# A change to a kernel

A Trainium2 kernel in raw Bass. Each change is traced through the code before it is run; then its result is given, and at the end why.

## The inputs

From the reference program:

~~~python
D_MODEL = 1024
BATCH = 1
SEQ = 256
DEPTH = 2
D_MIX = D_MODEL
HEAD_DIM = 64
RET_HEADS = 4
RET_WIDTH = RET_HEADS * HEAD_DIM
RET_CHUNK = 128
ROPE_BASE = 10000.0
NSA_HEADS = 8
NSA_KV_HEADS = 2
NSA_GROUP = NSA_HEADS // NSA_KV_HEADS
NSA_WIDTH = NSA_HEADS * HEAD_DIM
NSA_KV_WIDTH = NSA_KV_HEADS * HEAD_DIM
CMP_LEN = 32
CMP_STRIDE = 16
SEL_LEN = 64
N_SELECT = 16
WINDOW = 512
NSA_QBLOCK = 64
N_BRANCH = 3
FORCE_SCORE = 1.0e4
LRU_WIDTH = D_MIX - RET_WIDTH - NSA_WIDTH
LRU_BLOCKS = 4
LRU_BLOCK_DIM = LRU_WIDTH // LRU_BLOCKS
CONV_WIDTH = 4
LRU_C = 8.0
DEEPNORM_ALPHA = (2.0 * DEPTH) ** 0.25
DEEPNORM_BETA = (8.0 * DEPTH) ** -0.25
LN_EPS = 1e-5
IN_SIZES = (RET_WIDTH,) * 4 + (NSA_WIDTH,) + (NSA_KV_WIDTH,) * 6 + (NSA_WIDTH, NSA_HEADS * N_BRANCH, LRU_WIDTH, LRU_WIDTH)
D_IN = sum(IN_SIZES)
IN_SPLIT_POINTS = tuple(int(v) for v in np.cumsum(IN_SIZES)[:-1])
N_MIXERS = 2
DSW_GROUPS = ((128, 1), (512, 4), (2048, 16))
DSW_N_GROUPS = len(DSW_GROUPS)
def setup_inputs(seed=0):
    out = dict(first_inputs(seed))
    for name, value in second_inputs(seed + 1).items():
        if name != "x":
            out[name + "_2"] = value
    return out
def setup_inputs(seed=0):
    import zlib
    import numpy as np
    out = dict(_drawn_inputs(seed))
    spreads = {}
    factors = {'nsa_cmp_pos': 4.6,
     'lru_conv_b': 4.727,
     'lru_b_a': 8.0,
     'lru_b_x': 8.0,
     'norm_mix_2': 6.167,
     'norm_ffn_2': 3.516,
     'a_q_gain_2': 8.0,
     'a_k_gain_2': 8.0,
     'b_q_gain_2': 8.0,
     'b_k_gain_2': 8.0}
    for name, (base, spread) in spreads.items():
        noise = np.random.default_rng([zlib.crc32(name.encode()), seed]).standard_normal(out[name].shape)
        drawn = base * np.exp(spread * noise) if base else spread * noise
        out[name] = __import__('jax').numpy.asarray(drawn.astype(out[name].dtype))
    for name, factor in factors.items():
        out[name] = (out[name] * factor).astype(out[name].dtype)
    return out
~~~

## The kernel

This version passes the check below. Parts that the changes do not touch are left out, as marked.

~~~python
import math
from contextlib import ExitStack
import numpy as np
import concourse.bass as bass
from concourse import mybir
S = 256
TT = S // 128
D = 1024
KD = D // 128
HD = 64
LAYERS = 2
D_IN = 3352
D_FF = 4096
RET_HEADS, NSA_HEADS, NSA_GROUPS, DSW_GROUPS, DSW_HEADS, MOBA_HEADS = 4, 8, 2, 3, 8, 16
# ... lines 15 to 17 left out
COL = dict(rq=0, rk=256, rv=512, rg=768, nq=1024, nkc=1536, nvc=1664, nks=1792, nvs=1920,
           nkw=2048, nvw=2176, ng=2304, ngl=2816, lx=2840, lg=3096)
# ... lines 20 to 24 left out
    half = HD // 2
# ... lines 26 to 38 left out
    row = np.arange(128)
# ... lines 40 to 47 left out
    for kind, ok in enumerate([(dist >= 0) & (dist <= 128), (dist >= 0) & (dist % 4 == 0),
                               (dist >= 0) & (dist % 16 == 0), dist >= 0]):
# ... lines 50 to 55 left out
def build(nc, dram, out):
    F = mybir.dt.float32
# ... lines 58 to 63 left out
    FIRST = {}
    def add_blocks(name, w, row0, rows, col_list, form, use):
        FIRST.setdefault(name, len(BLOCKS))
        for c0, n in col_list:
# ... lines 68 to 97 left out
    X0, Y0, X1, Y1, DSW_U, DSW_Y, FFN0_U, MOBA_U, MOBA_Y, FFN1_U = range(10)
    LRU_CHUNK = [0, 1, 0, 1, 0, 0, 0, 0, 0, 0]
    ACT0 = [sum(ACTS[:i]) // 2 for i in range(11)]
# ... lines 101 to 107 stand in the diff
            return ctx.enter_context(nc.sbuf_tensor(name, shape, dt))
        def sem(name):
            return ctx.enter_context(nc.semaphore(name))
# ... lines 111 to 117 left out
        ident = sb("ident", [128, 128])
# ... lines 119 to 128 left out
        qk_gain = sb("qk_gain", [128, 2])
        conv_w = sb("conv_w", [128, LAYERS, 2, 4])
        lru_v = sb("lru_v", [128, LAYERS, 4, 2])
        lru_hb = sb("lru_hb", [128, LAYERS, 2, 2])
# ... lines 133 to 153 left out
        def cut(at, n, pattern=None, **sizes):
            v = area[:, at:at + n]
            return v.rearrange(pattern, **sizes) if pattern else v
        proj = cut(0, TT * 2840, "p (t n) -> p t n", t=TT)
        R = TT * 2840
# ... lines 159 to 162 left out
        lru_w = cut(R, 3584, "p (k c n) -> p k c n", k=7, c=2)
# ... lines 164 to 170 left out
        lru_T = cut(R, 1024, "p (c n) -> p c n", c=4)
# ... lines 172 to 190 left out
        qkv = cut(0, 9216, "p (t n) -> p t n", t=TT)
        sq = cut(9216, 1024, "p (t n) -> p t n", t=TT)
        stage = cut(10240, 3072, "p (s c n) -> p s c n", s=2, c=6)
# ... lines 194 to 198 left out
        ps = [ctx.enter_context(nc.psum_tensor(f"ps{i}", [128, 512], F)) for i in (0, 1)]
# ... lines 200 to 205 stand in the diff
        w_hi_done = sem("w_hi_done")
        w_lo_done = sem("w_lo_done")
        acc_ready = sem("acc_ready")
        acc_free = [sem("acc_free0"), sem("acc_free1")]
# ... lines 210 to 218 left out
        y_ready = sem("y_ready")
# ... lines 220 to 228 left out
        stg_ps = sem("stg_ps")
        stg_a = sem("stg_a")
        stg_d = sem("stg_d")
        rot_done = sem("rot_done")
        rs_ps = sem("rs_ps")
        rs_sb = sem("rs_sb")
# ... lines 235 to 253 left out
        t_ready = sem("t_ready")
        pt_a = sem("pt_a")
        pt_d = sem("pt_d")
        o_ready = sem("o_ready")
        o_free = sem("o_free")
        lru_x = sem("lru_x")
        lru_xc = sem("lru_xc")
        lru_z = sem("lru_z")
        lru_th = sem("lru_th")
# ... lines 263 to 270 left out
        qk_norm = sem("qk_norm")
# ... lines 272 to 277 left out
        dve_step = sem("dve_step")
# ... lines 279 to 284 stand in the diff
        for b, d in enumerate(BLOCKS):
            last_block[d["name"]] = b
        def blocks(name):
            return range(FIRST[name], last_block[name] + 1)
        def free_count(b):
            return sum(d["last"] for d in BLOCKS[:b])
        BIAS_BLOCK = 1
        def split_after(b, half):
            nxt = b + (AHEAD if half else AHEAD - 1)
            j = 1 - half
            return [CHUNK0[nxt] + j] if nxt < NB and j < BLOCKS[nxt]["kts"] // 4 else []
# ... lines 296 to 298 left out
        def _(sp):
# ... lines 300 to 306 left out
            for half in range(2):
                sp.wait_ge(acc_free[half], free_count(NB))
            sp.dma_start(out[0].rearrange("(t p) d -> p t d", p=128), x[:, :, :]).then_inc(out_done, 16)
            sp.wait_ge(out_done, 16)
        @block.gpsimd
# ... lines 312 to 318 stand in the diff
                for v in range(2):
# ... lines 320 to 336 left out
            with nc.allow_non_contiguous_dma(reason="vectors of one element per partition"):
# ... lines 338 to 364 left out
                                           dram[nm][l, n]).then_inc(small_in, 16)
# ... lines 366 to 372 stand in the diff
                for u in range(DSW_HEADS + MOBA_HEADS):
                    g = UNIT0[2] + u
# ... lines 375 to 391 left out
        def _(pe):
            def operand(b, k):
                name = BLOCKS[b]["name"]
                if name.startswith("down"):
                    pe.wait_ge(hl_done, HIDDEN0[int(name[-1])] + (BLOCKS[b]["act0"] + k) // 2 + 1)
# ... lines 397 to 403 stand in the diff
                for half in halves:
                    bank = ps[half]
                    if d["first"] and free_count(b):
# ... lines 407 to 413 stand in the diff
                            if half == 0 and k % 2 == 0:
# ... lines 415 to 426 left out
                            mm = pe.matmul(bank[:, 0:n], al, wh, start=False, stop=last)
                    else:
# ... lines 429 to 434 stand in the diff
# ... lines 435 to 438 left out
# ... lines 439 to 452 stand in the diff
# ... lines 453 to 460 left out
            def residual_acts(name, part):
                for t in range(TT):
                    pe.wait_ge(acc_free[t], free_count(last_block[name]) + part)
                    for i in (2 * part, 2 * part + 1):
                        for k in (0, 1):
                            mm = pe.transpose(act_bank[i][:, 128 * (2 * k + t):128 * (2 * k + t) + 128],
                                              x[:, t, 128 * (2 * i + k):128 * (2 * i + k) + 128], ident[:, :])
                        if t == TT - 1:
                            mm.then_inc(at_ps, 1)
            def normalized_acts(l):
                for t in range(TT):
                    pe.wait_ge(ln_norm, TT * l + t + 1)
                    for i in range(4):
                        for k in (0, 1):
                            mm = pe.transpose(act_bank[i][:, 128 * (2 * k + t):128 * (2 * k + t) + 128],
# ... lines 476 to 489 stand in the diff
                                          src[:, t, 128 * k:128 * k + 128], ident[:, :])
                    mm.then_inc(at_ps, 1)
# ... lines 492 to 521 left out
            def unit(ph, u, what):
# ... lines 523 to 542 left out
                if what == "scores":
                    if kind == "dsw":
# ... lines 545 to 548 left out
                        for g in range(3):
                            mm = pe.matmul(ps7[:, 128 * g:128 * g + 128], q[g][:, 0:128], k[g][:, 0:128], start=True, stop=True)
# ... lines 551 to 556 stand in the diff
                    mm.then_inc(s_ready, 1)
# ... lines 558 to 569 stand in the diff
                    quad = gu // 4
                    o = ps6 if kind == "dsw" else (ps7, ps6)[quad % 2]
                    if u % 4 == 0 and kind == "dsw":
                        pe.wait_ge(o_free, quad)
                    elif u % 4 == 0 and quad >= 2:
                        pe.wait_ge(o_free, quad - 1)
# ... lines 576 to 584 stand in the diff
                        pe.matmul(o[:, at + 64:at + 128], sl(g)[:, 0:128], v[g](0), start=g == 0, stop=False)
                        pe.matmul(o[:, at + 64:at + 128], sl(g)[:, 128:256], v[g](1), start=False, stop=g == parts - 1)
                    for g in range(parts):
                        mm = pe.matmul(o[:, at:at + 64], sl(g)[:, 256:384], v[g](0), start=g == 0, stop=g == parts - 1)
# ... lines 589 to 618 stand in the diff
                    unit(ph, u, "transposes")
# ... lines 620 to 643 stand in the diff
                    pe.wait_ge(acc_free[half], free_count(FIRST[f"in{l}"] + 3) + 1)
                for c in range(6):
                    if c >= 2:
                        pe.wait_ge((stg_a, stg_d)[c % 2], (s0 + c) // 2)
# ... lines 648 to 689 left out
            def hybrid(l):
# ... lines 691 to 703 left out
# ... lines 704 to 710 stand in the diff
                pe.wait_ge(small_in, SMALL)
                pe.wait_ge(lru_xc, 2 * l + 2)
                for half in range(2):
                    pe.wait_ge(acc_free[half], free_count(FIRST[f"out{l}"]))
# ... lines 715 to 718 left out
                mm.then_inc(lru_z, 1)
            pe.wait_ge(ident_in, 16)
# ... lines 721 to 742 stand in the diff
        @block.scalar
        def _(act):
# ... lines 745 to 784 left out
            def after_half(b, half):
                take(b, half)
                for c in split_after(b, half):
                    split_hi(c)
                if BLOCKS[b]["use"] == "relu2":
                    l = int(BLOCKS[b]["name"][-1])
                    hidden_hi(HIDDEN0[l] + 2 * (b - FIRST[BLOCKS[b]["name"]]) + half)
            def gemms(name, count=None, early=None):
                for b in blocks(name)[:count]:
                    for half in range(2):
                        after_half(b, half)
                        if early and b == last_block[name] and half == 0:
                            early()
                    if b == BIAS_BLOCK:
                        bias_vectors()
# ... lines 800 to 818 left out
            def normalized_hi(l):
# ... lines 820 to 825 left out
                for i in range(4):
                    act.wait_ge(at_ps, TRANS0[a] + i + 1)
                    for k in range(2):
                        kt = 2 * i + k
# ... lines 830 to 845 stand in the diff
                    if gu >= 16 and gu % 4 == 0:
                        act.wait_ge(o_free, gu // 4 - 3)
                    w1, w0 = S * parts, 128 * parts
                    dn = den[:, gu % 16, :]
                    act.activation(P[:, u % 2, 0:w1], P[:, u % 2, 0:w1], ACT.Exp, bias=ttr[:, u % 2, 1:2], scale=-1.0,
                                   accum_out=dn[:, 1:2])
                    act.activation(P[:, u % 2, w1:w1 + w0], P[:, u % 2, w1:w1 + w0], ACT.Exp, bias=ttr[:, u % 2, 0:1],
# ... lines 853 to 882 stand in the diff
                for c in (0, 2, 4):
                    act.wait_ge(stg_ps, STG0[l] + c + 1)
                    at, k = ((0, 2), None, (4, 2), None, (8, 1))[c]
                    act.activation(nT[:, at:at + k, :].rearrange("p c n -> p (c n)"), ps4[:, 0:S * k], ACT.Copy,
                                   scale=HD ** -0.5 if c == 0 else 1.0).then_inc(stg_a, 1)
            def hybrid(l):
# ... lines 889 to 902 left out
                for half in range(2):
                    act.wait_ge(acc_free[half], free_count(b + 1) + 1)
                act.activation(y[:, :, 0:256], proj[:, :, COL["rg"]:COL["rg"] + 256], ACT.Tanh, scale=0.5).then_inc(tanh_done, 1)
                act.wait_ge(cmp_t, l + 1)
# ... lines 907 to 925 stand in the diff
                act.activation(lru_w[:, 3, :, :].rearrange("p c n -> p (c n)"), nla, ACT.Exp, scale=-1.0)
                act.activation(lru_w[:, 4, :, :].rearrange("p c n -> p (c n)"), nla, ACT.Tanh).then_inc(lru_at, 1)
            def lru_root(l):
                act.wait_ge(lru_v2, l + 1)
                v2 = lru_w[:, 4, :, :].rearrange("p c n -> p (c n)")
                act.activation(v2, v2, ACT.Sqrt).then_inc(lru_m, 1)
            def lru_operand(l):
                act.wait_ge(lru_y, l + 1)
                act.wait_ge(acc_ready, 2 * last_block[f"in{l}"] + 2)
                act.activation(act_hi[:, 6:8, :].rearrange("p c n -> p (c n)"), lru_w[:, 5, :, :].rearrange("p c n -> p (c n)"), ACT.Copy).then_inc(at_hi, 1)
# ... lines 936 to 949 left out
            for l in range(LAYERS):
# ... lines 951 to 954 left out
# ... lines 955 to 961 stand in the diff
            acts_hi(FFN0_U, KD, gain=2)
            square_sums(1)
            gemms("up0")
# ... lines 965 to 971 stand in the diff
            acts_hi(FFN1_U, KD, gain=3)
# ... lines 973 to 976 left out
        def _(dve):
# ... lines 978 to 982 left out
            def spread(ap, dims):
                return bass.AP(ap.tensor, ap.offset, [ap.ap[0], *[list(d) for d in dims]])
            def split_lo(c):
                b, j = CHUNKS[c]
                n = BLOCKS[b]["n"]
                dve.wait_ge(w_hi_done, c + 1)
                hi = w_hi[:, b % AHEAD, 4 * j:4 * j + 4, 0:n]
                lo = w_lo[:, b % AHEAD, 4 * j:4 * j + 4, 0:n]
                dve.tensor_tensor(lo, w_raw[:, c % RAW, :, 0:n], hi.bitcast(F), ALU.subtract).then_inc(w_lo_done, 1)
# ... lines 992 to 1036 left out
            def after_half(b, half):
                take(b, half)
                for c in split_after(b, half):
                    split_lo(c)
                if BLOCKS[b]["use"] == "relu2":
                    l = int(BLOCKS[b]["name"][-1])
                    hidden_lo(HIDDEN0[l] + 2 * (b - FIRST[BLOCKS[b]["name"]]) + half)
            def gemms(name, count=None, early=None):
                for b in blocks(name)[:count]:
                    for half in range(2):
                        after_half(b, half)
                        if early and b == last_block[name] and half == 0:
                            early()
# ... lines 1050 to 1084 left out
            def rotate():
# ... lines 1086 to 1089 left out
                for e in range(2):
                    cos, sin = [spread(rope[:, i, 0, 0:1], [(half, 2), (0, 8), (1, half)]) for i in range(2)]
                    dve.tensor_tensor(part(rot, 0, e), part(proj, COL["rq"], e), cos, ALU.mult)
                    done(dve.tensor_tensor(part(rot_b, 0, e), part(proj, COL["rq"], 1 - e), sin, ALU.mult))
# ... lines 1094 to 1109 stand in the diff
                    if u >= 2:
                        dve.wait_ge(t_ready, PCH0[ph] + parts * (u - 1))
# ... lines 1112 to 1131 left out
                    dve.tensor_tensor_reduce(out=o0, in0=s0, in1=m0, scale=-1.0, scalar=3.0e38,
# ... lines 1133 to 1142 stand in the diff
                    sums = den[:, 4 * quad % 16:4 * quad % 16 + 4, :]
                    done(dve.reciprocal(rden[:, :, :], sums))
                    o = (ps6 if kind == "dsw" else (ps7, ps6)[quad % 2]).rearrange("p (h d) -> p h d", d=HD)
                    if kind == "nsa":
# ... lines 1147 to 1150 left out
                        dve.tensor_tensor(part, o, spread(rden[:, 0, 0:1], [(1, 8), (0, HD)]), ALU.mult).then_inc(o_free, 1)
# ... lines 1152 to 1189 stand in the diff
                    o = ps23[:, 512 * (h % 2):512 * (h % 2) + 384]
                    dve.tensor_tensor(ret_P[:, h, 0:S], o[:, 0:S], decay[:, h, :], ALU.mult)
                    dve.tensor_tensor(ret_P[:, h, S:384], o[:, S:384], decay[:, h, 0:128], ALU.mult).then_inc(rs_sb, 1)
# ... lines 1193 to 1271 left out
            def hybrid(l):
# ... lines 1273 to 1294 left out
                done(gate_silu(l, 0, 256, COL["rg"]))
# ... lines 1296 to 1310 stand in the diff
                xc = lru_w[:, 0]
# ... lines 1312 to 1320 left out
            def lru_gate(l):
                (xc, th_r, *_), (xf, _, ti, _, _, _, tg) = lru_views()
                dve.wait_ge(lru_th, l + 1)
                for c in range(2):
                    ins = dve.tensor_scalar(th_r[:, c, :], th_r[:, c, :], 1.0, lru_sp[:, 2 * l + c:2 * l + c + 1], ALU.add, ALU.mult)
                ins.then_inc(lru_nla, 1)
                dve.scalar_tensor_tensor(out=ti, in0=ti, scalar=1.0, in1=xf, op0=ALU.add, op1=ALU.mult)
                done(dve.scalar_tensor_tensor(out=tg, in0=tg, scalar=1.0, in1=lru_T[:, 2:4, :].rearrange("p c n -> p (c n)"), op0=ALU.add, op1=ALU.mult))
            def lru_square(l):
                _, (_, _, _, af, tf, rf, _) = lru_views()
                dve.wait_ge(lru_at, l + 1)
                done(dve.tensor_tensor(rf, af, af, ALU.mult))
                dve.scalar_tensor_tensor(out=tf, in0=rf, scalar=1.0, in1=tf, op0=ALU.add, op1=ALU.mult).then_inc(lru_v2, 1)
            def lru_scan(l, c):
                (_, _, _, a, t, res, _), (_, _, ti, _, tf, rf, tg) = lru_views()
                if c == 0:
                    dve.wait_ge(lru_m, l + 1)
                    done(dve.scalar_tensor_tensor(out=tf, in0=tf, scalar=0.5, in1=ti, op0=ALU.mult, op1=ALU.mult))
                done(dve.tensor_tensor_scan(res[:, c, :], a[:, c, :], t[:, c, :], 0.0, ALU.mult, ALU.add))
                if c == 1:
                    dve.scalar_tensor_tensor(out=rf, in0=rf, scalar=0.5, in1=tg, op0=ALU.mult, op1=ALU.mult).then_inc(lru_y, 1)
            def lru_operand(l):
                _, (_, _, _, _, _, rf, _) = lru_views()
                dve.wait_ge(at_hi, ACT0[2 * l + 1] + 1)
                dve.wait_ge(lru_y, l + 1)
                dve.tensor_tensor(act_lo[:, 6:8, :].rearrange("p c n -> p (c n)"), rf,
                                  act_hi[:, 6:8, :].rearrange("p c n -> p (c n)").bitcast(F), ALU.subtract).then_inc(at_lo, 1)
            def layer_norm(l):
                first, last = FIRST[f"out{l}"], last_block[f"out{l}"]
                dve.wait_ge(ln_in, 64 * (l + 1))
                if l:
# ... lines 1352 to 1361 stand in the diff
                    for tt, c in todo:
                        ins = dve.bn_stats(bn[:, tt, 6 * c:6 * c + 6], x[:, tt, 512 * c:512 * c + 512])
                    done(ins)
                    done(dve.bn_aggr(mv[:, t, :], bn[:, t, :]))
# ... lines 1366 to 1377 stand in the diff
                        kt = 2 * i + k
                        ins = dve.tensor_scalar(scaled[:, S * k:S * k + S], act_bank[i][:, S * k:S * k + S],
                                                gs[:, 0, kt:kt + 1], gs[:, 1, kt:kt + 1], ALU.mult, ALU.add)
                    done(ins)
# ... lines 1382 to 1387 stand in the diff
            def rms(i):
# ... lines 1389 to 1395 left out
            for l in range(LAYERS):
                hybrid(l)
                acts_lo((Y0, Y1)[l], 6)
# ... lines 1399 to 1405 stand in the diff
            acts_lo(FFN0_U, KD, gain=2)
            rms(1)
            gemms("up0")
# ... lines 1409 to 1415 stand in the diff
            acts_lo(FFN1_U, KD, gain=3)
# ... lines 1417 to 1432 left out
~~~

## The check

Each version is built for the chip and then run in the instruction-level simulator with its race detector on. The run must end, and the outputs must be finite and agree with the reference within bounds. A version can fail by a data race, a semaphore race, a deadlock, NaN or inf, wrong values, a read of memory that it has not written, or a refusal by the build. The simulator fills memory that was never written with NaN and refuses most reads of bytes that still belong to an earlier tile.

## Change 1, to the kernel above

~~~diff
--- before.py
+++ after.py
@@ -101,7 +101,13 @@
     TRANS0 = [sum(n // 2 - c for n, c in zip(ACTS[:i], LRU_CHUNK)) for i in range(10)]
     UNIT0 = [0, 16, 32, 40]
     PCH0 = [0, 16, 32, 56]
-    STG0 = [0, 8, 16, 40]
+    STG0 = [0, 8, 16, 32]
+    def emptied_by(ph, u, g):
+        if ph < 2:
+            return "a", 16 * ph + u + 1
+        if ph == 2:
+            return ("d", u + 1) if g == 1 else ("a", 32 + 2 * u + g // 2 + 1)
+        return ("a", 48 + u // 2 + 1) if u % 2 == 0 else ("d", 8 + u // 2 + 1)
     ctx = ExitStack()
     with ctx:
         def sb(name, shape, dt=F):
@@ -200,6 +206,7 @@
         ps23 = ctx.enter_context(nc.psum_tensor("ps23", [128, 1024], F))
         ps4, ps5, ps6, ps7 = [ctx.enter_context(nc.psum_tensor(f"ps{i}", [128, 512], F)) for i in (4, 5, 6, 7)]
         tr_bank = [ps4, ps5]
+        spare_bank = ps
         act_bank = [ps4, ps5, ps23[:, 0:512], ps23[:, 512:1024]]
         bias_vec = nc.dram_tensor("bias_vec", [4, 16, 384], F, kind="Internal").ap()
         w_arrived = [sem(f"w_arrived{i}") for i in range(RAW)]
@@ -279,6 +286,14 @@
         small_in = sem("small_in")
         NEEDS = {"in0": X0, "out0": Y0, "in1": X1, "out1": Y1, "dsw": DSW_U, "dswo": DSW_Y,
                  "up0": FFN0_U, "moba": MOBA_U, "mobao": MOBA_Y, "up1": FFN1_U}
+        def t_bank(ph, u, g):
+            return (ps4, ps5, ps[0])[g] if ph == 2 else tr_bank[u % 2]
+        def stage_plan(ph, p):
+            first = p < 2
+            b23 = (ps4, ps5) if first else (ps[0], ps[1])
+            if ph == 3:
+                return [(b23[c], [0], c) for c in range(2)]
+            return [(tr_bank[c], [0, 1], c) for c in range(2)] + [(b23[c], [2], c) for c in range(2)]
         AFTER = {"dswo": FFN0_U, "down0": MOBA_U, "mobao": FFN1_U}
         USED_BY = ["in0", "out0", "in1", "out1", "dsw", "dswo", "up0", "moba", "mobao", "up1"]
         last_block = {}
@@ -312,7 +327,7 @@
         def _(pool):
             def compression_operands(l):
                 if l:
-                    pool.wait_ge(y_ready, l)
+                    pool.wait_ge(y_ready, 2 * l)
                     pool.wait_ge(lru_y, l)
                 for v in range(2):
                     pool.dma_start(cw[:, v], dram["nsa_cmp_w"][l, v].rearrange("(m q) e -> q m e", q=128)).then_inc(cw_in, 16)
@@ -366,7 +381,7 @@
                 for l in range(LAYERS):
                     if l:
                         compression_operands(l)
-                    pool.wait_ge(y_ready, l + 1)
+                    pool.wait_ge(y_ready, 2 * l + 2)
                     for i, nm in enumerate(("ln_g", "ln_b")):
                         pool.dma_start(ln_v[:, i, :], dram[nm][l].partition_broadcast(128)).then_inc(ln_in, 16)
                         pool.dma_start(ln_f[:, i, :], dram[nm][l].rearrange("(c p) -> p c", p=128)).then_inc(ln_in, 16)
@@ -397,7 +412,7 @@
                 elif b == FIRST[name]:
                     a = NEEDS[name]
                     pe.wait_ge(at_lo, min(ACT0[a] + LRU_CHUNK[a] + k // 2 + 1, ACT0[a + 1]))
-            def gemm(b, halves=(0, 1), midway=None):
+            def gemm(b, halves=(0, 1), midway=None, at=4):
                 d = BLOCKS[b]
                 slot, n = b % AHEAD, d["n"]
                 hidden = d["name"].startswith("down")
@@ -407,7 +422,7 @@
                         pe.wait_ge(acc_free[half], free_count(b))
                     if d["form"] == "tok":
                         for k in range(d["kts"]):
-                            if half == 0 and k == 4 and midway:
+                            if half == 0 and k == at and midway:
                                 midway()
                             if half == 0 and k % 4 == 0:
                                 pe.wait_ge(w_lo_done, CHUNK0[b] + k // 4 + 1)
@@ -429,6 +444,8 @@
                         for f in (2 * half, 2 * half + 1):
                             o = bank[:, (f % 2) * S:(f % 2) * S + S]
                             cols = slice(128 * f, 128 * f + 128)
+                            if f == 3 and midway:
+                                midway()
                             for k in range(d["kts"]):
                                 if f == 0 and k % 4 == 0:
                                     pe.wait_ge(w_lo_done, CHUNK0[b] + k // 4 + 1)
@@ -439,14 +456,18 @@
                                 pe.matmul(o, wh, act_lo[:, k, :], start=False, stop=False)
                                 mm = pe.matmul(o, wl, act_hi[:, k, :], start=False, stop=k == d["kts"] - 1)
                     mm.then_inc(acc_ready, 1)
-            def gemms(name, count=None, midway=None):
+            def gemms(name, count=None, midway=None, at=4, between=None):
                 for b in blocks(name)[:count]:
-                    if name in AFTER and b == last_block[name]:
+                    if between and b == last_block[name]:
+                        gemm(b, [0])
+                        between()
+                        gemm(b, [1])
+                    elif name in AFTER and b == last_block[name]:
                         gemm(b, [0])
                         residual_acts(name, 0)
                         gemm(b, [1])
                     else:
-                        gemm(b, midway=midway if b == FIRST[name] else None)
+                        gemm(b, midway=midway if b == FIRST[name] else None, at=at)
                     if b == BIAS_BLOCK:
                         bias_vectors()
             def bias_vectors():
@@ -476,14 +497,14 @@
                                               x[:, t, 128 * (2 * i + k):128 * (2 * i + k) + 128], ident[:, :])
                         if t == TT - 1:
                             mm.then_inc(at_ps, 1)
-            def transpose_acts(a, src, kts):
+            def transpose_acts(a, src, kts, chunks=None):
                 if a == X0:
                     pe.wait_ge(x_in, 16)
-                elif a in (Y0, Y1):
-                    pe.wait_ge(y_ready, 1 + (a == Y1))
-                elif a in (DSW_Y, MOBA_Y):
-                    pe.wait_ge(o_free, {DSW_Y: UNIT0[2] + DSW_HEADS, MOBA_Y: UNIT0[3] + MOBA_HEADS}[a] // 4)
-                for i in range(kts // 2):
+                for i in range(kts // 2) if chunks is None else chunks:
+                    if a in (Y0, Y1):
+                        pe.wait_ge(y_ready, 2 * (a == Y1) + (2 if i == 2 else 1))
+                    if a in (DSW_Y, MOBA_Y):
+                        pe.wait_ge(o_free, UNIT0[2 if a == DSW_Y else 3] // 4 + i + 1)
                     for q in range(4):
                         k, t = 2 * i + q // 2, q % 2
                         mm = pe.transpose(act_bank[i][:, 128 * q:128 * q + 128],
@@ -551,6 +572,8 @@
                     else:
                         if u >= 2:
                             pe.wait_ge(ttr_done, gu - 1)
+                        elif kind == "nsa":
+                            pe.wait_ge(rs_sb, RET_HEADS * ph + 3 + u)
                         o = ps23[:, 512 * (u % 2):512 * (u % 2) + 384]
                         pe.matmul(o[:, 0:S], q[0][:, 128:256], k[0][:, :], start=True, stop=True)
                         mm = pe.matmul(o[:, S:384], q[0][:, 0:128], k[0][:, 0:128], start=True, stop=True)
@@ -558,12 +581,9 @@
                 if what == "transposes":
                     pe.wait_ge(p_ready, gu + 1)
                     for g in range(parts):
-                        c = PCH0[ph] + parts * u + g
-                        if g >= 2:
-                            pe.wait_ge((pt_a, pt_d)[c % 2], c // 2)
                         at = (S * g, S * g + 128, S * parts + 128 * g)
                         for i in range(3):
-                            mm = pe.transpose(tr_bank[c % 2][:, 128 * i:128 * i + 128],
+                            mm = pe.transpose(t_bank(ph, u, g)[:, 128 * i:128 * i + 128],
                                               P[:, u % 2, at[i]:at[i] + 128], ident[:, :])
                         mm.then_inc(t_ready, 1)
                 if what == "output":
@@ -576,9 +596,9 @@
                     if kind == "nsa" and u == 4:
                         pe.wait_ge(ro_used, ph + 1)
                     c = PCH0[ph] + parts * u
-                    for g in range(min(parts, 2)):
-                        last = c + g + (2 if g + 2 < parts else 0)
-                        pe.wait_ge((pt_a, pt_d)[last % 2], last // 2 + 1)
+                    for g in range(parts):
+                        engine, n = emptied_by(ph, u, g)
+                        pe.wait_ge({"a": pt_a, "d": pt_d}[engine], n)
                     sl = lambda g: PT[:, (c - PCH0[ph] + g) % slots, :]
                     at = 128 * (u % 4)
                     for g in range(parts):
@@ -589,30 +609,34 @@
                     if u % 4 == 3:
                         mm.then_inc(o_ready, 1)
             def stage_pair(ph, p):
-                parts = 3 if ph == 2 else 1
-                for g in range(parts):
-                    for c in range(2):
-                        if g:
-                            s = STG0[ph] + 2 * parts * p + 2 * (g - 1) + c
-                            pe.wait_ge((stg_a, stg_d)[c], s // 2 + 1)
+                plan = stage_plan(ph, p)
+                for i, (bank, gs, c) in enumerate(plan):
+                    if p < 2 and i >= 2:
+                        s = STG0[ph] + len(plan) * p + i - 2
+                        pe.wait_ge((stg_a, stg_d)[c], s // 2 + 1)
+                    for j, g in enumerate(gs):
                         c0 = 512 * (3 * c + g) + 128 * p if ph == 2 else 1024 * c + 128 * p
                         for t in range(2):
-                            mm = pe.transpose(tr_bank[c][:, 128 * t:128 * t + 128],
-                                              qkv[:, t, c0:c0 + 128], ident[:, :])
-                        mm.then_inc(stg_ps, 1)
+                            at = S * j + 128 * t
+                            mm = pe.transpose(bank[:, at:at + 128], qkv[:, t, c0:c0 + 128], ident[:, :])
+                    mm.then_inc(stg_ps, 1)
             def staged(ph, p):
-                s = STG0[ph] + 2 * (3 if ph == 2 else 1) * (p + 1)
+                s = STG0[ph] + len(stage_plan(ph, p)) * (p + 1)
                 pe.wait_ge(stg_a, s // 2)
                 pe.wait_ge(stg_d, s // 2)
-            def attention(ph, units, hooks={}):
-                pairs = units // 2 if ph >= 2 else 0
-                if pairs:
+            def attention_start(ph):
+                if ph >= 2:
                     stage_pair(ph, 0)
                     staged(ph, 0)
                 unit(ph, 0, "scores")
                 unit(ph, 1, "scores")
-                if pairs:
+                if ph >= 2:
                     stage_pair(ph, 1)
+            def attention(ph, units, hooks={}):
+                pairs = units // 2 if ph >= 2 else 0
+                if ph >= 2:
+                    for half in range(2):
+                        pe.wait_ge(acc_free[half], free_count(FIRST[("dswo", "mobao")[ph - 2]]))
                 for u in range(units):
                     if pairs and u % 2 == 0 and u // 2 + 1 < pairs:
                         staged(ph, u // 2 + 1)
@@ -620,24 +644,14 @@
                     if u + 2 < units:
                         unit(ph, u + 2, "scores")
                     if pairs and u % 2 and (u + 3) // 2 < pairs:
-                        c = PCH0[ph] + u
-                        pe.wait_ge((pt_a, pt_d)[c % 2], c // 2 + 1)
+                        if ph == 2:
+                            for g in range(3):
+                                engine, n = emptied_by(ph, u, g)
+                                pe.wait_ge({"a": pt_a, "d": pt_d}[engine], n)
                         stage_pair(ph, (u + 3) // 2)
                     unit(ph, u, "output")
                     if u in hooks:
                         hooks[u]()
-            def dsw_attention(ph, units):
-                stage_pair(ph, 0)
-                staged(ph, 0)
-                unit(ph, 0, "scores")
-                for u in range(units):
-                    if u + 1 < units:
-                        if (u + 1) % 2 == 0:
-                            stage_pair(ph, (u + 1) // 2)
-                            staged(ph, (u + 1) // 2)
-                        unit(ph, u + 1, "scores")
-                    unit(ph, u, "transposes")
-                    unit(ph, u, "output")
             def nsa_transposes(l):
                 s0 = STG0[l]
                 for half in range(2):
@@ -704,7 +718,7 @@
                 gemm(b + 2, [0])
                 compressed_output(l)
                 retention_scores(l, (2, 3))
-                gemm(b + 2, [1])
+                gemm(b + 2, [1], midway=lambda: attention_start(l))
                 retention_output(l)
                 attention(l, 16, {6: lambda: lru(l)})
             def lru(l):
@@ -721,22 +735,23 @@
             transpose_acts(X0, x, KD)
             for l in range(LAYERS):
                 hybrid(l)
-                transpose_acts((Y0, Y1)[l], y, 6)
-                gemms(f"out{l}")
+                transpose_acts((Y0, Y1)[l], y, 6, (0, 1))
+                gemms(f"out{l}", midway=lambda: transpose_acts((Y0, Y1)[l], y, 6, (2,)))
                 normalized_acts(l)
-            gemms("dsw")
-            pe.wait_ge(qk_norm, 6)
-            dsw_attention(2, DSW_HEADS)
-            transpose_acts(DSW_Y, y, 4)
-            gemms("dswo")
+            def start(ph):
+                pe.wait_ge(qk_norm, (6, 10)[ph - 2])
+                attention_start(ph)
+            gemms("dsw", between=lambda: start(2))
+            attention(2, DSW_HEADS)
+            transpose_acts(DSW_Y, y, 4, (0,))
+            gemms("dswo", midway=lambda: transpose_acts(DSW_Y, y, 4, (1,)), at=2)
             residual_acts("dswo", 1)
             gemms("up0")
             gemms("down0")
-            gemms("moba", midway=lambda: residual_acts("down0", 1))
-            pe.wait_ge(qk_norm, 10)
+            gemms("moba", midway=lambda: residual_acts("down0", 1), between=lambda: start(3))
             attention(3, MOBA_HEADS)
-            transpose_acts(MOBA_Y, y, KD)
-            gemms("mobao")
+            transpose_acts(MOBA_Y, y, KD, (0, 1, 2))
+            gemms("mobao", midway=lambda: transpose_acts(MOBA_Y, y, KD, (3,)))
             residual_acts("mobao", 1)
             gemms("up1")
             gemms("down1")
@@ -830,16 +845,19 @@
                         ins = act.activation(act_hi[:, kt, :], act_bank[i][:, S * k:S * k + S], ACT.Identity,
                                              bias=gs[:, 1, kt:kt + 1], scale=gs[:, 0, kt:kt + 1])
                     ins.then_inc(at_hi, 1)
-            def units(ph, n, hooks={}):
+            def units(ph, n, hooks={}, start=False):
                 kind = ("nsa", "nsa", "dsw", "moba")[ph]
                 parts = 3 if kind == "dsw" else 1
                 P, PT, slots = (nsa_P, nsa_PT, 2) if kind == "nsa" else (big_P, big_PT, 4)
                 def staged(p):
-                    for g in range(parts):
-                        s = STG0[ph] + 2 * parts * p + 2 * g
-                        act.wait_ge(stg_ps, s + 1)
-                        act.activation(stage[:, p % 2, 2 * g, :], ps4[:, 0:S], ACT.Copy,
-                                       scale=qk_gain[:, ph - 2:ph - 1]).then_inc(stg_a, 1)
+                    plan = stage_plan(ph, p)
+                    for i, (bank, gs, c) in enumerate(plan):
+                        if c == 0:
+                            act.wait_ge(stg_ps, STG0[ph] + len(plan) * p + i + 1)
+                            g = gs[0]
+                            act.activation(stage[:, p % 2, 2 * g:2 * g + 2 * len(gs):2, :],
+                                           bank[:, 0:S * len(gs)].rearrange("p (g n) -> p g n", n=S), ACT.Copy,
+                                           scale=qk_gain[:, ph - 2:ph - 1]).then_inc(stg_a, 1)
                 def softmax(u):
                     gu = UNIT0[ph] + u
                     act.wait_ge(ttr_done, gu + 1)
@@ -853,30 +871,23 @@
                                    scale=-1.0, accum_out=dn[:, 0:1]).then_inc(p_ready, 1)
                 def transposed(u):
                     for g in range(parts):
-                        c = PCH0[ph] + parts * u + g
-                        if c % 2 == 0:
-                            act.wait_ge(t_ready, c + 1)
-                            act.activation(PT[:, (c - PCH0[ph]) % slots, :], ps4[:, 0:384], ACT.Copy).then_inc(pt_a, 1)
-                if ph >= 2:
-                    staged(0)
-                softmax(0)
-                if parts == 1:
+                        if emptied_by(ph, u, g)[0] == "a":
+                            act.wait_ge(t_ready, PCH0[ph] + parts * u + g + 1)
+                            act.activation(PT[:, (parts * u + g) % slots, :], t_bank(ph, u, g)[:, 0:384], ACT.Copy).then_inc(pt_a, 1)
+                if start:
+                    if ph >= 2:
+                        staged(0)
+                    softmax(0)
                     if ph >= 2:
                         staged(1)
                     softmax(1)
+                    return
                 for u in range(n):
-                    if parts == 1:
-                        transposed(u)
-                        if ph >= 2 and u % 2 and u + 3 < n:
-                            staged((u + 3) // 2)
-                        if u + 2 < n:
-                            softmax(u + 2)
-                    else:
-                        if (u + 1) % 2 == 0 and u + 1 < n:
-                            staged((u + 1) // 2)
-                        transposed(u)
-                        if u + 1 < n:
-                            softmax(u + 1)
+                    transposed(u)
+                    if ph >= 2 and u % 2 and u + 3 < n:
+                        staged((u + 3) // 2)
+                    if u + 2 < n:
+                        softmax(u + 2)
                     if u in hooks:
                         hooks[u]()
             def nsa_transposed(l):
@@ -907,19 +918,21 @@
                 act.activation(cmp_PT, ps4[:, 0:256], ACT.Copy).then_inc(cmp_pt, 1)
                 act.wait_ge(cmp_blk, 2 * l + 2)
                 after_half(b + 2, 0)
+                units(l, 16, start=True)
                 if l == 0:
                     act.wait_ge(lam_abs, 1)
                     act.activation(lam_exp[:, :], lam_exp[:, :], ACT.Exp, scale=-1.0).then_inc(lam_e, 1)
                 after_half(b + 2, 1)
-                units(l, 16, {6: lambda: lru_gates(l), 8: lambda: lru_decay(l), 10: lambda: lru_root(l),
-                              13: lambda: lru_operand(l)})
-            def lru_gates(l):
-                act.wait_ge(lru_z, l + 1)
-                for c in range(2):
-                    act.activation(lru_w[:, 1, c, :], ps[0][:, S * c:S * c + S], ACT.Tanh, bias=lru_hb[:, l, 0, c:c + 1], scale=0.5)
-                for c in range(2):
-                    act.activation(lru_w[:, 2, c, :], ps[1][:, S * c:S * c + S], ACT.Tanh, bias=lru_hb[:, l, 1, c:c + 1], scale=0.5)
-                act.activation(lru_w[:, 6, :, :].rearrange("p c n -> p (c n)"), lru_T[:, 2:4, :].rearrange("p c n -> p (c n)"), ACT.Tanh, scale=0.5).then_inc(lru_th, 1)
+                units(l, 16, {**{6 + i: (lambda i=i: lru_gates(l, i)) for i in range(3)}, 10: lambda: lru_decay(l),
+                              12: lambda: lru_root(l), 15: lambda: lru_operand(l)})
+            def lru_gates(l, step):
+                if step < 2:
+                    act.wait_ge(lru_z, l + 1)
+                    for c in range(2):
+                        act.activation(lru_w[:, 1 + step, c, :], ps[step][:, S * c:S * c + S], ACT.Tanh,
+                                       bias=lru_hb[:, l, step, c:c + 1], scale=0.5)
+                else:
+                    act.activation(lru_w[:, 6, :, :].rearrange("p c n -> p (c n)"), lru_T[:, 2:4, :].rearrange("p c n -> p (c n)"), ACT.Tanh, scale=0.5).then_inc(lru_th, 1)
             def lru_decay(l):
                 act.wait_ge(lru_nla, l + 1)
                 nla = lru_w[:, 1, :, :].rearrange("p c n -> p (c n)")
@@ -955,7 +968,7 @@
                 if l == 0:
                     act.wait_ge(x_new, 1)
             square_sums(0)
-            gemms("dsw")
+            gemms("dsw", early=lambda: units(2, DSW_HEADS, start=True))
             units(2, DSW_HEADS)
             acts_hi(DSW_Y, 4)
             gemms("dswo")
@@ -965,7 +978,7 @@
             gemms("down0", early=lambda: acts_hi(MOBA_U, KD, 1, (0, 1), False))
             acts_hi(MOBA_U, KD, 1, (2, 3), False)
             square_sums(2)
-            gemms("moba")
+            gemms("moba", early=lambda: units(3, MOBA_HEADS, start=True))
             units(3, MOBA_HEADS)
             acts_hi(MOBA_Y, KD)
             gemms("mobao")
@@ -1094,16 +1107,19 @@
                 for e in range(2):
                     ins = dve.tensor_tensor(part(rot, 0, e), part(rot, 0, e), part(rot_b, 0, e), (ALU.subtract, ALU.add)[e])
                 ins.then_inc(rot_done, 1)
-            def units(ph, n, hooks={}):
+            def units(ph, n, hooks={}, start=False):
                 kind = ("nsa", "nsa", "dsw", "moba")[ph]
                 parts = 3 if kind == "dsw" else 1
                 P, PT, slots = (nsa_P, nsa_PT, 2) if kind == "nsa" else (big_P, big_PT, 4)
                 w1 = S * parts
                 def staged(p):
-                    for g in range(parts):
-                        s = STG0[ph] + 2 * parts * p + 2 * g + 1
-                        dve.wait_ge(stg_ps, s + 1)
-                        dve.tensor_copy(stage[:, p % 2, 2 * g + 1, :], ps5[:, 0:S]).then_inc(stg_d, 1)
+                    plan = stage_plan(ph, p)
+                    for i, (bank, gs, c) in enumerate(plan):
+                        if c == 1:
+                            dve.wait_ge(stg_ps, STG0[ph] + len(plan) * p + i + 1)
+                            g = gs[0]
+                            dve.tensor_copy(stage[:, p % 2, 2 * g + 1:2 * g + 2 * len(gs):2, :],
+                                            bank[:, 0:S * len(gs)].rearrange("p (g n) -> p g n", n=S)).then_inc(stg_d, 1)
                 def logits(u):
                     gu = UNIT0[ph] + u
                     dve.wait_ge(s_ready, gu + 1)
@@ -1133,10 +1149,9 @@
                                              op0=ALU.add, op1=ALU.min, accum_out=ttr[:, u % 2, 0:1]).then_inc(ttr_done, 1)
                 def transposed(u):
                     for g in range(parts):
-                        c = PCH0[ph] + parts * u + g
-                        if c % 2 == 1:
-                            dve.wait_ge(t_ready, c + 1)
-                            dve.tensor_copy(PT[:, (c - PCH0[ph]) % slots, :], ps5[:, 0:384]).then_inc(pt_d, 1)
+                        if emptied_by(ph, u, g)[0] == "d":
+                            dve.wait_ge(t_ready, PCH0[ph] + parts * u + g + 1)
+                            dve.tensor_copy(PT[:, (parts * u + g) % slots, :], t_bank(ph, u, g)[:, 0:384]).then_inc(pt_d, 1)
                 def quad_output(u0):
                     quad = (UNIT0[ph] + u0) // 4
                     dve.wait_ge(o_ready, quad + 1)
@@ -1152,38 +1167,32 @@
                         dve.wait_ge(o_free, quad + 1)
                         yv = spread(y[:, 0, 256 + HD * h:257 + HD * h], [(HD, 4), (D, 2), (1, HD)])
                         done(dve.tensor_tensor(yv, yv, part.rearrange("p (h t) d -> p h t d", t=2), ALU.add))
+                        if br:
+                            gated = spread(proj[:, 0, COL["ng"] + HD * h:COL["ng"] + HD * h + 1], [(HD, 4), (2840, 2), (1, HD)])
+                            dve.tensor_tensor(yv, yv, gated, ALU.mult).then_inc(y_ready, 1)
                     else:
                         yv = spread(y[:, 0, HD * u0:HD * u0 + 1], [(HD, 4), (D, 2), (1, HD)])
                         dve.tensor_tensor(yv, o.rearrange("p (h t) d -> p h t d", t=2),
                                           spread(rden[:, 0, 0:1], [(2, 4), (1, 2), (0, HD)]), ALU.mult).then_inc(o_free, 1)
-                if ph >= 2:
-                    staged(0)
-                logits(0)
-                if parts == 1:
+                if start:
+                    if ph >= 2:
+                        staged(0)
+                    logits(0)
                     logits(1)
                     if ph >= 2:
                         staged(1)
+                    return
                 for u in range(n):
-                    if parts == 1:
-                        transposed(u)
-                        if u + 2 < n:
-                            logits(u + 2)
-                        if ph >= 2 and u % 2 and u + 3 < n:
-                            staged((u + 3) // 2)
-                        if u % 4 == 0 and u:
-                            quad_output(u - 4)
-                    else:
-                        if u + 1 < n:
-                            if (u + 1) % 2 == 0:
-                                staged((u + 1) // 2)
-                            logits(u + 1)
-                        transposed(u)
-                        if u % 4 == 3:
-                            quad_output(u - 3)
+                    transposed(u)
+                    if u + 2 < n:
+                        logits(u + 2)
+                    if ph >= 2 and u % 2 and u + 3 < n:
+                        staged((u + 3) // 2)
+                    if u % 4 == 0 and u:
+                        quad_output(u - 4)
                     if u in hooks:
                         hooks[u]()
-                if parts == 1:
-                    quad_output(n - 4)
+                quad_output(n - 4)
             def decay_scores(l, heads):
                 for h in heads:
                     dve.wait_ge(rs_ps, RET_HEADS * l + h + 1)
@@ -1296,15 +1305,14 @@
                 after_half(b + 2, 0)
                 compressed_output(l)
                 decay_scores(l, (2, 3))
+                units(l, 16, start=True)
                 if l == 0:
                     small_params()
                 after_half(b + 2, 1)
                 units(l, 16, {**{i: (lambda i=i: retention_norm(l, i)) for i in range(4)},
-                              4: lambda: lru_conv(l, 0), 5: lambda: lru_conv(l, 1), 7: lambda: lru_gate(l),
-                              9: lambda: lru_square(l), 11: lambda: lru_scan(l, 0), 12: lambda: lru_scan(l, 1),
-                              14: lambda: lru_operand(l)})
-                g = y[:, :, 256:768]
-                dve.tensor_tensor(g, g, proj[:, :, COL["ng"]:COL["ng"] + 512], ALU.mult).then_inc(y_ready, 1)
+                              4: lambda: lru_conv(l, 0), 5: lambda: lru_conv(l, 1), 9: lambda: lru_gate(l),
+                              11: lambda: lru_square(l), 13: lambda: lru_scan(l, 0), 14: lambda: lru_scan(l, 1)})
+                lru_operand(l)
             def lru_views():
                 return [lru_w[:, i] for i in range(7)], [lru_w[:, i].rearrange("p c n -> p (c n)") for i in range(7)]
             def lru_conv(l, c):
@@ -1352,10 +1360,8 @@
                     dve.tensor_tensor(ln_fs, ln_f, spread(norm_g[:, 0, 0:1], [(0, 2), (1, KD)]), ALU.mult).then_inc(ln_fs_done, 1)
                 for half in range(2):
                     after_half(first, half)
-                after_half(last, 0)
                 for t in range(TT):
-                    if t:
-                        take(last, 1)
+                    take(last, t)
                     dve.wait_ge(acc_free[0], free_count(last) + 1)
                     dve.wait_ge(acc_free[1], free_count(last) + t)
                     todo = ((0, 0), (0, 1), (1, 0)) if t == 0 else ((1, 1),)
@@ -1366,12 +1372,13 @@
                     rsqrt(mv[:, t, 1:2], 1.0, 1e-5, st[:, 1, t:t + 1])
                     dve.tensor_scalar(x[:, t, :], x[:, t, :], mv[:, t, 0:1], st[:, 1, t:t + 1],
                                       ALU.subtract, ALU.mult).then_inc(ln_norm, 1)
-                for c in split_after(last, 1):
-                    split_lo(c)
             def normalized_lo(l):
                 a = (X1, DSW_U)[l]
                 gs = (ln_f, ln_fs)[l]
                 for i in range(4):
+                    if i == 2:
+                        for c in split_after(last_block[f"out{l}"], 0):
+                            split_lo(c)
                     dve.wait_ge(at_hi, ACT0[a] + i + 1)
                     scaled = y[:, i % 2, 0:512]
                     for k in range(2):
@@ -1382,6 +1389,8 @@
                     lo = act_lo[:, 2 * i:2 * i + 2, :].rearrange("p k n -> p (k n)")
                     hi = act_hi[:, 2 * i:2 * i + 2, :].rearrange("p k n -> p (k n)").bitcast(F)
                     dve.tensor_tensor(lo, scaled, hi, ALU.subtract).then_inc(at_lo, 1)
+                for c in split_after(last_block[f"out{l}"], 1):
+                    split_lo(c)
                 dve.wait_ge(at_ps, TRANS0[a] + 4)
                 done(dve.tensor_tensor(x[:, :, :], x[:, :, :], spread(ln_v[:, 0, 0:1], [(0, 2), (1, D)]), ALU.mult))
                 dve.tensor_tensor(x[:, :, :], x[:, :, :], spread(ln_v[:, 1, 0:1], [(0, 2), (1, D)]), ALU.add).then_inc(x_new, 1)
@@ -1399,7 +1408,7 @@
                 layer_norm(l)
                 normalized_lo(l)
             rms(0)
-            gemms("dsw")
+            gemms("dsw", early=lambda: units(2, DSW_HEADS, start=True))
             units(2, DSW_HEADS)
             acts_lo(DSW_Y, 4)
             gemms("dswo")
@@ -1409,7 +1418,7 @@
             gemms("down0", early=lambda: acts_lo(MOBA_U, KD, 1, (0, 1)))
             acts_lo(MOBA_U, KD, 1, (2, 3))
             rms(2)
-            gemms("moba")
+            gemms("moba", early=lambda: units(3, MOBA_HEADS, start=True))
             units(3, MOBA_HEADS)
             acts_lo(MOBA_Y, KD)
             gemms("mobao")
~~~

### Trace

1. Hunks, in order.
   - `STG0` last entry 40→32; new `emptied_by` gives engine and count for `pt_a`/`pt_d`.
   - `spare_bank = ps` is a name only. `t_bank` and `stage_plan` choose ps4, ps5, ps[0], ps[1].
   - Pool: `y_ready` thresholds become `2*l` and `2*l+2`.
   - PE `gemm`/`gemms`: `at`, `between`, and a hook at `f == 3`.
   - `transpose_acts`: per-chunk waits on `y_ready`/`o_free`. NSA scores 0 and 1 wait on `rs_sb`.
   - PE transposes, output, `stage_pair`, `staged`, `attention_start`; `dsw_attention` removed.
   - PE main order: starts inside gemms, last chunk transposes midway.
   - ACT and DVE `units`: a `start` part, `staged` by plan, `transposed` by `emptied_by`; LRU hooks moved.
   - DVE gating goes into `quad_output`; `lru_operand` goes after `units`; `split_lo` is deferred in `layer_norm`.

2. Staging counts. Phase 2 has 4 pairs of 4 items, numbers 16..31, so phase 3 starts at 32. The c values alternate 0,1, so even numbers are `stg_a` and odd ones `stg_d`. Pair 0, i=2: s=16, wait `stg_a` 9, which is item 16's increment on the old basis. Pair 1: s=20, wait 11. `staged(2,0)` waits 10 and 10. Phase 3 ends at 48. The counts agree.

3. Emptying counts. NSA: ACT only, 1..16 and 17..32. DSW unit 0: a 33, d 1, a 34; unit 7: a 47, d 8, a 48. MoBA unit 0: a 49, unit 1: d 9, unit 15: d 16. ACT and DVE copy in this order.

4. Does removing the g≥2 wait in the transposes let PE overwrite an uncopied bank? In DSW the three parts have three banks. `output(u-1)` waits for all three parts of u-1 before `transposes(u)`. PT slots (3u+g)%4: unit 1 takes 3,0,1, and its `t_ready` comes after `output(0)` on PE, whose matmuls complete in order. In NSA `output(u-1)` waits the same way. Closed.

5. Stage banks. For p≥2 in DSW, ps4/ps5 take groups 0 and 1 (columns 0..511) and ps[0]/ps[1] take group 2. `stage_pair(2,2)` at u=1 follows the waits a 35, d 2, a 36. At u=2 `staged(2,2)` precedes the transposes. Pairs 0 and 1 use ps4/ps5 only, with a wait before group 2. Slices `0:4:2`, `4:6:2`, `1:4:2`, `5:6:2` give 0,2 / 4 / 1,3 / 5, as the scores expect. The stage half for pair 2 was last read by scores 0 and 1, which precede its `stg_ps` on PE. PE, ACT and DVE all stage pairs 2 and 3 at u=1 and u=3 (u+3<8). Closed.

6. Do ps[0]/ps[1] collide with the projection now that the start runs inside it? `attention` first waits `acc_free[half]` for `free_count(FIRST["dswo"])`, so every dsw block has been taken. MoBA waits likewise. Afterwards `output(7)` waits for ps[0]'s last copy before dswo writes it.

7. Are q and k ready at the early start? Nine dsw blocks of 512 put q and k in the first six, and `qk_norm` 6 is awaited in the last; MoBA has q and k in four of six, awaited as 10. The increments themselves are left out. V is read only in `output`, after the `acc_free` waits.

8. Start order, DSW. PE: stage 0, scores 0, scores 1, stage 1. DVE: staged 0, logits 0, logits 1, staged 1. ACT: staged 0, softmax 0, staged 1, softmax 1. Stage 1's mid wait needs DVE past logits 1, whose scores are already issued. The DSW score wait lies in omitted lines; a wait on the preceding logits fits both orders. P[u%2] for u=2 waits `t_ready` 16+3, that is unit 0's transposes. No cycle.
   DSW quads now lag: PE at u=4 does transposes 4, scores 6, then output 4 waiting `o_free` 9; DVE does transposed 4, logits 6, `quad_output(0)`, which needs only output 3. No cycle.

9. Hybrid start. `gemm(b+2,[1])` runs the hook only in the feature form, at f=3; the feature views `lru_T` and half-bank LRU columns fit that form, though the block table is left out. Group f=2 has ended and scores write other banks. Score 0 waits `rs_sb` 4l+3 (head 2, same bank), score 1 waits 4l+4 (head 3). DVE reaches those decays before `start`. ACT's softmax 0 and 1 need these logits and, in layer 1, softmax 0 also waits for `o_free` 1, which comes from layer 0. Whether `nsa_P` shares bytes with something `retention_output` still reads is in omitted allocations.

10. LRU chain. PE z at 6; ACT gates at 6, 7, 8; DVE gate at 9; ACT decay at 10; DVE square at 11; ACT root at 12; DVE scans at 13 and 14; ACT operand at 15; DVE operand after the units. Trip 11: DVE logits 13 needs transposes 11, so softmax 11, which ACT did at trip 9. Trip 13: logits 15 needs softmax 13, done at ACT trip 11, before root. `lru_y` comes at DVE trip 14. Each wait points backward.

11. Gating. `y_ready` rises on the two br≠0 quads of a layer: 1,2 then 3,4. `done(...)` fences the add before the multiply, which needs an earlier same-engine write; the Trainium skill, on the Vector engine page, says the drain alone does not make this safe. Chunks 0,1 wait 2l+1 and chunk 2 waits 2l+2. The retention columns are written in DVE hooks 0..3, earlier. Pool's 2l+2 keeps the whole layer's gating.
    But the old increment followed `lru_operand` on DVE, which waited for ACT's read; now `lru_w[:,5]` can still be read after `y_ready` 2l+2 and `lru_y`. Can Pool's `cw` or `ln_v` DMA hit those floats, R+2560..3071 at that R? A `cw` of 2·16·64 = 2048 floats starting at the same R would end before them, but its place and those of `ln_v`, `ln_f` are omitted. Possible, not shown.

12. Midway chunks. At out k=4, `y_ready` 2l+2 comes from DVE's final quad, which needs output 15 only, already issued. Chunk 2 goes to ps23's first half, whose logits 14 ended before `p_ready` of 14. dswo k=2 waits `o_free` 10; mobao k=4 waits 14, while chunk 3 is first needed at k=6. MoBA chunk 2 waits 13, after DVE's logits 14 in trip 12. Accumulation in ps[0] is untouched by transposes in other banks; the Trainium skill's PSUM page limits bit clearing to the written bank.

13. MoBA start reuses ps4, ps5, ps23 after `residual_acts`: the first moba block waits `at_lo` for all chunks, so ACT and DVE have read them. Quad 10 goes to ps7, whose DSW scores are consumed; quad 11 waits `o_free` 10, past DSW's last ps6 quad.

14. Deferred `split_lo`: half 0's chunk at i==2, half 1's after the loop; order is kept. ACT's `split_hi` runs in its own `after_half`. The next gemm needs the later chunk only at k=4, after DVE reaches it without needing that gemm. No cycle.

15. Weighing. No printed line yields a certain fault. The candidate is a data race from the weaker `y_ready` over aliased LRU bytes, resting on unseen addresses. The riskiest printed access is DSW transposes into ps[0], closed by the `acc_free` waits in `attention` and the `emptied_by` waits in `output`. The forecast is a pass.

Verdict before the run: it passes the check (chance of passing: 71 in 100).

### Result

The version passed the check.

## Why change 1 passed

A near version failed with a data race:

~~~text
PsumBankConflict: PSUM bank conflict (core 0): PE WRITE(ps23) and the earlier PE WRITE(ps23) both use PSUM bank 3, partitions 0-31, and nothing orders them: the earlier instruction is PE instruction #438 and engine PE is only synchronized with PE instructions through #384. PSUM collision: two Tensor Engine matmuls from different row tiles (stationary operands at SBUF partitions 64 and 0, tiling mode 64x128) write the same PSUM bank quadrant (partitions 0-127 and 0-127) without ordering. The PE array runs different row tiles of one tiling mode concurrently; on trn2 this is NRT error 1004 (PSUM_COLLISION) at 4 or more fp32 columns per matmul and silently wrong sums at 1-2 columns.
[cut]
~~~

From that version to this one:

~~~diff
--- before.py
+++ after.py
@@ -573,4 +573,6 @@
                         if u >= 2:
                             pe.wait_ge(ttr_done, gu - 1)
+                        elif kind == "nsa":
+                            pe.wait_ge(rs_sb, RET_HEADS * ph + 3 + u)
                         o = ps23[:, 512 * (u % 2):512 * (u % 2) + 384]
                         pe.matmul(o[:, 0:S], q[0][:, 128:256], k[0][:, :], start=True, stop=True)
~~~

The easiest place to break is PSUM bank 3, the second half of `ps23`. The change issues `attention_start(l)` inside `gemm(b + 2, [1], ...)`, the call that follows `retention_scores(l, (2, 3))`, instead of after `retention_output(l)`. The NSA scores for `u` = 0 and 1 go to `ps23[:, 512 * (u % 2):...]`. DVE's `decay_scores` reads heads 2 and 3 from the same halves by `h % 2`.

The near version lacked only `pe.wait_ge(rs_sb, RET_HEADS * ph + 3 + u)`. Its message reports two PE writes to `ps23`, bank 3, with stationary operands at partitions 64 and 0 and nothing ordering them. The pair is likely retention head 3 against NSA score 1; the message does not name them.

With the line, score 0 waits for `4*ph + 3` (head 2 decayed) and score 1 for `4*ph + 4` (head 3 decayed). DVE raises `rs_sb` only after reading the bank, and it waits `rs_ps` first, so the earlier PE write has completed.

The deciding rule, that different row tiles of one tiling mode may not write one bank quadrant unordered, is in the message and on the Trainium skill's PSUM page. The wait also keeps PE from overwriting scores before DVE reads them; no run shows that separately (not run). In the old order `retention_output(l)` stood between; its waits are left out.

On a chip. No chip run of this version is shown, and a pass in the simulator leaves that open.

The trace in hindsight. The forecast was right. Step 9 decided it, with the correct `rs_sb` counts 4l+3 and 4l+4, but it did not mention row tiles, and step 15 ranked DSW transposes into `ps[0]` as riskier.

Step 8 is false: "waits `t_ready` 16+3". `PCH0[2]` is 32, so the value is 35. Step 14 is false: "needs the later chunk only at k=4". The split after the loop is `split_after(..., 1)`, where `j = 1 - half` is 0, so that chunk gates k = 0 of its block.

The pass settles, for this checker, the doubts about `nsa_P` (step 9) and about `cw` and `ln_v` (step 11). Steps 7, 9 and 11 rested partly on left-out lines.

To carry over. When matmuls are moved earlier on PE, check who last wrote and read their PSUM bank. If the stationary operands start at different partitions in one tiling mode and the matmuls write the same bank quadrant, require a wait or an explicit drain that proves the earlier write complete, since PE queue order does not suffice.
